# A change to a kernel

A Trainium2 kernel in raw Bass. Each change is traced through the code before it is run; then its result is given, and at the end why.

## The inputs

From the reference program:

~~~python
D_MODEL = 1024
BATCH = 1
SEQ = 256
DEPTH = 1
HEAD_DIM = 64
N_Q_HEADS = 8
N_KV_HEADS = 2
Q_PER_KV = N_Q_HEADS // N_KV_HEADS
ATTN_WIDTH = N_Q_HEADS * HEAD_DIM
KV_WIDTH = N_KV_HEADS * HEAD_DIM
WINDOW = 128
ATTN_BLOCK = WINDOW
ROPE_THETA = 10000.0
CONV_WIDTH = D_MODEL - ATTN_WIDTH
CONV_K = 3
IN_PROJ_WIDTH = ATTN_WIDTH + 2 * KV_WIDTH + 3 * CONV_WIDTH
SPLITS = (ATTN_WIDTH, ATTN_WIDTH + KV_WIDTH, ATTN_WIDTH + 2 * KV_WIDTH,
          ATTN_WIDTH + 2 * KV_WIDTH + CONV_WIDTH, ATTN_WIDTH + 2 * KV_WIDTH + 2 * CONV_WIDTH)
PEER_HEADS = 8
PEER_KEYS = 128
PEER_EXPERTS = PEER_KEYS * PEER_KEYS
PEER_TOPK = 16
PEER_QDIM = 256
PEER_HALF = PEER_QDIM // 2
PEER_CHUNK = 128
N_MOD = 6
EPS = 1e-6
NEG = -1e30
N_META = 16
S5_WIDTH = D_MODEL // 2
S5_GROUP = 16
S5_GROUPS = S5_WIDTH // S5_GROUP
S5_STATE = 64
DT_MIN = 1e-3
DT_MAX = 1e-1
M_HEADS = 4
M_DK = D_MODEL // 8
M_DV = D_MODEL // 4
M_QK_WIDTH = M_HEADS * M_DK
M_V_WIDTH = M_HEADS * M_DV
M_CHUNK = 64
def setup_inputs(seed=0):
    out = dict(first_inputs(seed))
    for name, value in second_inputs(seed + 1).items():
        if name != "x":
            out[name + "_2"] = value
    return out
def setup_inputs(seed=0):
    import zlib
    import numpy as np
    out = dict(_drawn_inputs(seed))
    spreads = {}
    factors = {'norm1_g': 6.857,
     'q_norm_g': 8.0,
     'k_norm_g': 8.0,
     'sinks': 64.0,
     'attn_out_g': 8.0,
     'conv_out_g': 8.0,
     'norm2_g': 8.0,
     'peer_wq': 3.906,
     'peer_subkeys': 3.933,
     'peer_u': 4.337,
     'peer_v': 3.873,
     'qk_conv_b_2': 8.0,
     's5_lambda_re_2': 64.0,
     's5_lambda_im_2': 58.248,
     's5_log_dt_2': 60.952,
     's5_b_re_2': 64.0,
     's5_b_im_2': 64.0,
     's5_c_re_2': 64.0,
     's5_c_im_2': 64.0,
     'm_norm_g_2': 7.803,
     'ln1_b_2': 2.681,
     'b_up_2': 4.607,
     'ln2_b_2': 2.759}
    for name, (base, spread) in spreads.items():
        noise = np.random.default_rng([zlib.crc32(name.encode()), seed]).standard_normal(out[name].shape)
        drawn = base * np.exp(spread * noise) if base else spread * noise
        out[name] = __import__('jax').numpy.asarray(drawn.astype(out[name].dtype))
    for name, factor in factors.items():
        out[name] = (out[name] * factor).astype(out[name].dtype)
    return out
~~~

## The kernel

This version passes the check below. Parts that the changes do not touch are left out, as marked.

~~~python
from contextlib import ExitStack
import math
import numpy as np
import concourse.bass as bass
from concourse import mybir
ALU = mybir.AluOpType
ACT = mybir.ActivationFunctionType
F32 = mybir.dt.float32
U32 = mybir.dt.uint32
I32 = mybir.dt.int32
X = mybir.AxisListType.X
P = 128
D = 1024
KD = D // P
SEQ = 256
TT = SEQ // P
META = 16
LEN = META + SEQ
HD = 64
NQ, NKV = 8, 2
QPK = NQ // NKV
AW = NQ * HD
QKW = (NQ + NKV) * HD
CW = D - AW
CT = CW // P
THETA = 10000.0
EPS = 1e-6
LN_EPS = 1e-5
NEG = -1e30
HEADS, KEYS, TOPK = 8, 128, 16
HP = 2 * HEADS
S5G, S5H, S5P = 32, 16, 64
SI = S5G * S5P // P
MH, DK, DV = 4, 128, 256
FF = 4 * D
ALPHA = 2.0 ** 0.25
LOWEST = -3.0e38
TWO_PI = 2.0 * math.pi
C1 = 6.28125
C2 = float(np.float32(np.round((TWO_PI - C1) * 2.0 ** 22) / 2.0 ** 22))
C3 = TWO_PI - C1 - C2
PI_IN = 3.1415925
RING = 3
CHUNK = 4096
GW = 12
STEPS = 8
NR = 6
ACC = 4
ROUTE = 2 * TOPK
EXPERTS = HEADS * TOPK
SUM_BANK = 2
WQ_AT = {4: 8, 6: 9, 8: 10, 10: 11, 20: 12, 24: 13, 28: 14, 32: 15}
SCORE_AT = {12: 2, 34: 3}
PACK = [("c", KD), ("conv_w", 3 * CT), ("conv_g", CT), ("b_uqk", 12), ("qk_w", 32), ("qk_b", 8),
        ("lam_re", SI), ("lam_im", SI), ("s5_d", 4), ("b_up", FF // P)]
PACK_AT, PACK_W = {}, 0
for _name, _w in PACK:
    PACK_AT[_name] = (PACK_W, PACK_W + _w)
    PACK_W += _w
U0, Q0, K0, V0, O0, IF0, GS0, GM0 = 0, 512, 1024, 1536, 2560, 3584, 3592, 4616
def plan():
    chunks, groups = [], []
    def add(name, w, c, n, k0=0, kt=KD, gs=()):
        chunks.append((name, w, k0, kt, c, n))
        groups.append(list(gs))
    def ada(lo, hi):
        for i in range(lo, hi):
            add("ada", "ada_w", 512 * i, 512, gs=[("ada", i)])
    ada(0, 4)
    add("in1", "w_in", 0, 512, gs=[("q1", t) for t in range(TT)])
    add("in1", "w_in", 512, 256, gs=[("kv1", t) for t in range(TT)])
    for j, nm in enumerate(("cb", "cc", "cu")):
        add("in1", "w_in", 768 + 512 * j, 512, gs=[(nm, m) for m in range(4)])
    ada(4, 12)
    for n in range(2):
        add("out1", "w_out", 512 * n, 512, gs=[("out1", TT * n + t) for t in range(TT)])
    for n in range(4):
        add("wq", "peer_wq", 512 * n, 512, gs=[("wq", 4 * n + m) for m in range(4)])
    by_tile = [(nm + str(t), m) for t in range(TT) for nm in ("u", "q2", "k2") for m in range(4)]
    for nm, c in (("u", U0), ("q2", Q0), ("k2", K0)):
        add("in2", "w_in_2", c, 512, gs=by_tile if nm == "k2" else [])
    for n in range(2):
        add("in2", "w_in_2", V0 + 512 * n, 512, gs=[("v2", 3 * n + t) for t in range(3)])
    for nm, c in (("o2", O0), ("gs", GS0), ("gm", GM0)):
        for n in range(2):
            add("in2", "w_in_2", c + 512 * n, 512, gs=[(nm, TT * n + t) for t in range(TT)])
    for n in range(2):
        add("glu", "s5_w_glu_2", D * n, D, kt=4, gs=[("glu", 4 * n + i) for i in range(4)])
    for n in range(2):
        add("mo", "m_w_out_2", 512 * n, 512, gs=[("mo", TT * n + t) for t in range(TT)])
# ... lines 91 to 97 left out
CHUNKS, GROUPS = plan()
LAST_USE = {i: gs[-1] for i, gs in enumerate(GROUPS) if gs}
LAST_WQ = max(i for i, c in enumerate(CHUNKS) if c[0] == "wq")
for _i, _nm in enumerate(("u1", "q21", "k21")):
    LAST_USE[LAST_WQ + 1 + _i] = (_nm, 3)
NARROW = {("wq", _i): (0, 1) for _i in range(8, HP)}
for _i in range(4):
    NARROW.update({("u0", _i): (6, 7), ("q20", _i): (6, 7), ("k20", _i): (0, 1)})
GROUP_BANK, GROUP_USE = {}, {}
# ... lines 107 to 116 left out
def build(nc, T, out):
    with ExitStack() as ctx:
        def sb(name, shape, dt=F32):
            return ctx.enter_context(nc.sbuf_tensor(name, shape, dt))
        def sem(name):
            return ctx.enter_context(nc.semaphore(name))
        def over(ap, axis, n):
            ap = ap.unsqueeze(axis)
            shape = list(ap.shape)
            shape[axis] = n
            return ap.broadcast_to(shape)
        ring = sb("weight_ring", [P, RING, CHUNK])
        xres = sb("xres", [P, TT, D])
        featT = sb("featT", [P, KD, LEN])
        hbuf = sb("hbuf", [P, TT, D])
        modr = sb("modr", [P, 6 * D])
        wk = sb("work", [P, 8704])
        G = sb("gathered", [P, GW * D])
# ... lines 135 to 140 left out
        iota_t = sb("iota_t", [P, LEN])
        iota16 = sb("iota16", [P, TOPK])
        zeros = sb("zeros", [P, P])
        rope_t = sb("rope_t", [P, 4, TT, HD // 2])
        inv_freq = sb("inv_freq", [P, HD // 2])
        uT = sb("uT", [P, 4, LEN])
        expert_idx = sb("expert_idx", [P, 2, ROUTE], U32)
        expert_gate = sb("expert_gate", [P, 2, ROUTE])
        bn = sb("bn", [P, TT, 2, 6])
        mv = sb("mean_var", [P, TT + 1, 2])
        dots = sb("dots", [P, TOPK])
        gel = sb("gel", [P, TOPK])
        wgt = sb("wgt", [P, TOPK])
        st = sb("stats", [P, 96])
        pos_i = sb("pos_i", [P, TT], I32)
# ... lines 156 to 161 left out
        psum = ctx.enter_context(nc.psum_tensor("psum", [P, 8, 512], F32))
        def pk(name):
            a, b = PACK_AT[name]
            return pack[:, a:b]
# ... lines 166 to 168 left out
        S = G[:, 3840:4864].rearrange("p (j k) -> p j k", j=QPK)
# ... lines 170 to 183 left out
        qpT = wk[:, 0:4096].rearrange("p (a t) -> p a t", a=HP)
        skT = wk[:, 4096:6144].rearrange("p (a k) -> p a k", a=HP)
        rt = wk[:, 6144:8704]
        cand = rt[:, 512:1024].rearrange("p (h n) -> p h n", h=2)
        onehot = rt[:, 1024:1536]
        vals = rt[:, 1536:1600].rearrange("p (a k) -> p a k", a=4)
        ids_u = rt[:, 1600:1664].bitcast(U32).rearrange("p (a k) -> p a k", a=4)
        ids_f = rt[:, 1664:1728].rearrange("p (h s k) -> p h s k", s=2, k=TOPK)
        top = rt[:, 1728:1760].rearrange("p (h k) -> p h k", h=2)
        pos_u = rt[:, 1760:1792].bitcast(U32).rearrange("p (h k) -> p h k", h=2)
        ab_u = rt[:, 1792:1856].bitcast(U32).rearrange("p (s n) -> p s n", s=2)
        ab_f = rt[:, 1856:1920].rearrange("p (s n) -> p s n", s=2)
        pick = rt[:, 1920:1984].rearrange("p (s n) -> p s n", s=2)
        rsm = rt[:, 1984:1988]
        sc = wk[:, 0:4096].rearrange("p (b t a k) -> p b t a k", b=4, t=TT, a=4)
        rows = G[:, :].rearrange("p (s n) -> p s n", s=NR)
        diag = modr[:, 0:D].rearrange("p (s n) -> p s n", s=8)
        peer_out = modr[:, D:2 * D]
        ln0_g, ln0_b = vec[:, 0:D], vec[:, D:2 * D]
        xmeta = wk[0:META, 4096:5120]
        bc_raw = wk[:, 5120:6144].rearrange("p (s i h) -> p s i h", s=4, i=SI)
        bb = wk[:, 6144:7168].rearrange("p (s i h) -> p s i h", s=4, i=SI)
        bd = wk[:, 7168:8192].rearrange("p (s n) -> p s n", s=2)
        s5c = wk[:, 8192:8448].rearrange("p (s i) -> p s i", s=16)
        s5k = wk[:, 8448:8464].bitcast(I32)
        turn_b = [mask[:, :, :].rearrange("p b (i n) -> p (b i) n", n=16),
                  rope_t[:, :, :, :].rearrange("p a t (i n) -> p (a t i) n", n=16)]
        turn_ang_a = wk[:, 0:544].rearrange("p (s i n) -> p s i n", s=2, i=SI)
        turn_ang_b = wk[:, 544:1056].rearrange("p (s i n) -> p s i n", s=2, i=SI)
        turn_k = wk[:, 1056:1328].bitcast(I32).rearrange("p (i n) -> p i n", i=SI)
        turn_kf = wk[:, 1328:1600].rearrange("p (i n) -> p i n", i=SI)
# ... lines 215 to 226 left out
        row_b = G[0:MH, 11392:12208].rearrange("p (s n) -> p s n", s=3)
        QW = 4 * LEN
        s5t = [wk[:, QW * i:QW * (i + 1)].rearrange("p (i n) -> p i n", i=4) for i in range(8)]
        PT = wk[:, 0:3072].rearrange("p (b h n) -> p b h n", b=3, h=MH)
        hm = wk[:, 3072:5120].rearrange("p (t n) -> p t n", t=TT)
        tmp2 = wk[:, 5120:7168].rearrange("p (t n) -> p t n", t=TT)
        ffT = wk[:, 0:8192].rearrange("p (k n) -> p k n", k=FF // P)
        m_norm, ln1_g, ln1_b = vec[:, 0:D], vec[:, D:2 * D], vec[:, 2 * D:3 * D]
        ln2_g, ln2_b = modr[:, 0:D], modr[:, D:2 * D]
        fin = G[:, 0:2048].rearrange("p (t n) -> p t n", t=TT)
        ring_full = [sem(f"ring_full{i}") for i in range(RING)]
        bank_full = [sem(f"bank_full{i}") for i in range(8)]
        bank_free = [sem(f"bank_free{i}") for i in range(8)]
        turned = sem("turned")
        turn_read = sem("turn_read")
        row_full = [sem(f"row_full{i}") for i in range(NR)]
        slot_free = [sem(f"slot_free{i}") for i in range(NR)]
        S_ = {}
        def flag(name):
            if name not in S_:
                S_[name] = sem(name)
            return S_[name]
        def group_wait(eng, name, i):
            g = (name, i)
            eng.wait_ge(bank_full[GROUP_BANK[g]], GROUP_USE[g] + 1)
        def bank_of(name, i):
            return psum[:, GROUP_BANK[(name, i)], :]
        def read_out(ins, name, i):
            ins.then_inc(bank_free[GROUP_BANK[(name, i)]], 1)
        block = ctx.enter_context(nc.Block())
        ss, sd, rs = (st[:, 2 * i:2 * i + 2] for i in range(3))
        qss, qrs = st[:, 12:32], st[:, 32:52]
# ... lines 259 to 280 left out
        turns += [("if", c, 0) for c in range(2)] + [("bd", c, 0) for c in range(2)]
        turns += [("ga", 0, 0), ("den", 0, 0)]
        for nm in ("hm", "mix", "hb"):
            turns += [(nm, t, q) for t in range(TT) for q in range(2)]
        turn_no = {u: n for n, u in enumerate(turns)}
        def turn_bank(*u):
            return psum[:, 4 + turn_no[u] % 2, :]
        def turn_wait(eng, *u):
            eng.wait_ge(turned, turn_no[u] + 1)
        def turn_read_wait(eng, *u):
            eng.wait_ge(turn_read, turn_no[u] + 1)
        def read_wait(eng, name, i):
            g = (name, i)
            eng.wait_ge(bank_free[GROUP_BANK[g]], GROUP_USE[g] + 1)
        def summed_wait(eng, t):
            e = EXPERTS * (t + 1) - 1
            eng.wait_ge(slot_free[e % NR], e // NR + 1)
        def tile_range(t):
            return (0 if t == 0 else META + P), META + (t + 1) * P
        def rowvec(name, lo, hi):
            return T[name][lo:hi].partition_broadcast(P)
        @block.sync
        def _(sp):
            for c, (_, w, k0, kt, col, n) in enumerate(CHUNKS):
                if c >= RING:
                    if c - RING in LAST_USE:
                        group_wait(sp, *LAST_USE[c - RING])
                    else:
                        sp.wait_ge(flag("down_used"), c - RING - (len(CHUNKS) - 8) + 1)
                dst = ring[:, c % RING, 0:kt * n].rearrange("p (k n) -> p k n", k=kt)
                src = T[w].rearrange("(k p) n -> p k n", p=P)[:, k0:k0 + kt, col:col + n]
                sp.dma_start(dst, src).then_inc(ring_full[c % RING], 16)
                if c == LAST_WQ + RING:
# ... lines 314 to 331 left out
        def _(pool):
# ... lines 333 to 337 left out
            pool.iota(iota_t[:, :], [[1, LEN]], base=0, channel_multiplier=0,
                      allow_small_or_imprecise_dtypes=True)
            pool.iota(iota16[:, :], [[1, TOPK]], base=0, channel_multiplier=0,
                      allow_small_or_imprecise_dtypes=True)
            for j in range(HD // 2):
                pool.memset(inv_freq[:, j:j + 1], float(np.float32(THETA) ** np.float32(-2.0 * j / HD)))
            pool.drain()
            pool.affine_select(out=ident[:, :], in_=ident[:, :], compare_op=ALU.not_equal, fill=1.0,
                               base=0, pattern=[[-1, P]], channel_multiplier=1)
            pool.affine_select(out=mask[:, 0, :], in_=mask[:, 0, :], compare_op=ALU.is_gt, fill=NEG,
                               base=0, pattern=[[1, P]], channel_multiplier=-1)
            pool.affine_select(out=mask[:, 1, :], in_=mask[:, 1, :], compare_op=ALU.is_ge, fill=NEG,
                               base=0, pattern=[[-1, P]], channel_multiplier=1)
            pool.affine_select(out=causal[:, :], in_=causal[:, :], compare_op=ALU.is_ge, fill=0.0,
                               base=0, pattern=[[1, P]], channel_multiplier=-1)
            pool.memset(eps_c, EPS)
            pool.memset(ln_eps_c, LN_EPS)
            pool.drain().then_inc(flag("consts"), 1)
            for e in range(TT * EXPERTS):
                r, k, slot = e // ROUTE, e % ROUTE, e % NR
                if k == 0:
                    pool.wait_ge(flag("idx_ready"), r + 1)
                if e >= NR:
                    pool.wait_ge(slot_free[slot], e // NR)
                pool.indirect_dma_start(
                    rows[:, slot, :], None, T["peer_uv"],
                    bass.IndirectOffsetOnAxis(ap=expert_idx[:, r % 2, k:k + 1], axis=0),
                ).then_inc(row_full[slot], 16)
            for t in range(3):
                for n in range(2):
                    read_wait(pool, "v2", 3 * n + t)
            pool.wait_ge(flag("in_bias2"), 64)
            pool.tensor_tensor(vtok[0:META, 0, :], vtok[0:META, 0, :], vec[0:META, 0:D], ALU.add)
            pool.tensor_tensor(vtok[:, 1:3, :], vtok[:, 1:3, :], over(vec[:, 0:D], 1, TT),
                               ALU.add).then_inc(flag("v_ready"), 1)
            for i, (nm, dst) in enumerate((("o2", otok), ("gs", gs), ("gm", gm))):
                for j in range(2 * TT):
                    read_wait(pool, nm, j)
                pool.tensor_tensor(dst, dst, over(vec[:, D * (i + 1):D * (i + 2)], 1, TT),
                                   ALU.add).then_inc(flag("gate_biased"), 1)
            pool.drain()
            pool.dma_start(m_norm, rowvec("m_norm_g_2", 0, D)).then_inc(flag("in_ln1"), 16)
            pool.dma_start(ln1_g, rowvec("ln1_g_2", 0, D)).then_inc(flag("in_ln1"), 16)
# ... lines 381 to 385 left out
        def _(pe):
            used = [0]
            def begin_turn(*u):
                if turn_no[u] >= 2:
                    pe.wait_ge(turn_read, turn_no[u] - 1)
                return turn_bank(*u)
            def transpose_tile(name, t, src, rows_=P, ready=None):
                for q in range(2):
                    bank = begin_turn(name, t, q)
                    if ready and q == 0:
                        pe.wait_ge(*ready)
                    for j in range(4):
                        k = 4 * q + j
                        last = pe.transpose(bank[:, j * rows_:(j + 1) * rows_],
                                            src[:, k * P:(k + 1) * P], ident[0:rows_, 0:rows_])
                    last.then_inc(turned, 1)
            def next_chunk():
                c = used[0]
                used[0] += 1
                pe.wait_ge(ring_full[c % RING], 16 * (c // RING + 1))
                kt, n = CHUNKS[c][3], CHUNKS[c][5]
                return ring[:, c % RING, 0:kt * n].rearrange("p (k n) -> p k n", k=kt)
            def group(name, i, lhs, rhs, kt, m, n):
                bank, use = GROUP_BANK[(name, i)], GROUP_USE[(name, i)]
                if use:
                    pe.wait_ge(bank_free[bank], use)
                for k in range(kt):
                    last = pe.matmul(psum[0:m, bank, 0:n], lhs(k), rhs(k),
                                     start=(k == 0), stop=(k == kt - 1))
                last.then_inc(bank_full[bank], 1)
            def by_token(name, i, t, w, src, n=512, col=0, kt=KD, base=0, m=P):
                group(name, i, lambda k: src[:, k, base + t * P:base + t * P + m],
                      lambda k: w[:, k, col:col + n], kt, m, n)
            def by_feature(name, i, w, m, lo, hi):
                group(name, i, lambda k: w[:, k, m * P:(m + 1) * P], lambda k: featT[:, k, lo:hi],
                      KD, P, hi - lo)
            def ada(i):
                w = next_chunk()
                group("ada", i, lambda k: crep[:, k, :], lambda k: w[:, k, :], KD, P, 512)
            pe.wait_ge(flag("crep_ready"), 1)
            pe.wait_ge(flag("consts"), 1)
            for i in range(4):
                ada(i)
            def tile_by_tile(name, src, ready, products, turn=None, before=None):
                w = {}
                units = 1 if turn else 2
                def tile(t):
                    if turn:
                        turn(t)
                    else:
                        transpose_tile(name, t, src[:, t, :], ready=(flag(ready), t + 1))
# ... lines 437 to 448 left out
            def two_chunks(nm):
                return [(nm, lambda t: t, 512), (nm, lambda t: TT + t, 512)]
            def first_chunk(name, ready, nm):
                w = next_chunk()
                transpose_tile(name, 0, hbuf[:, 0, :], ready=(flag(ready), 1))
                turn_read_wait(pe, name, 0, 1)
                for t in range(TT):
                    lo, hi = t * P, (t + 1) * P
                    for m in range(4):
# ... lines 458 to 463 left out
                        if t == 0 and m == 2:
                            transpose_tile(name, 1, hbuf[:, 1, :], ready=(flag(ready), 2))
                        if t:
                            last.then_inc(bank_full[bank], 1)
                    if t == 0:
                        turn_read_wait(pe, name, 1, 1)
            tile_by_tile("h1", hbuf, "h1_ready", [("q1", lambda t: t, 512), ("kv1", lambda t: t, 256)])
            for nm in ("cb", "cc", "cu"):
                w = next_chunk()
# ... lines 473 to 523 left out
            def turn_attention(t):
                bank = begin_turn("m", t, 0)
                pe.wait_ge(flag("attn_normed"), t + 1)
                for j in range(4):
                    last = pe.transpose(bank[:, j * P:(j + 1) * P], attn[:, t, j * P:(j + 1) * P],
                                        ident[:, :])
                last.then_inc(turned, 1)
            tile_by_tile("m", None, None, two_chunks("out1"), turn=turn_attention,
                         before="conv_merged")
            def score_step(b):
                for a in range(4 * b, 4 * b + 4):
                    read_wait(pe, "wq", a)
                for t in range(TT):
                    bank = begin_turn("sc", t, b)
                    for j in range(4):
                        last = pe.matmul(bank[:, j * KEYS:(j + 1) * KEYS],
                                         qpT[:, 4 * b + j, t * P:(t + 1) * P], skT[:, 4 * b + j, :],
                                         start=True, stop=True)
                    last.then_inc(turned, 1)
            first_chunk("h2", "h2_ready", "wq")
            pe.wait_ge(flag("in_sk"), 16)
            score_step(0)
            w = next_chunk()
            for m in range(4):
                by_feature("wq", 4 + m, w, m, 0, SEQ)
            score_step(1)
            def sum_expert(e):
                slot = e % NR
                pe.wait_ge(flag("diag_full"), e + 1)
                for half in range(2):
                    mm = pe.matmul(psum[:, SUM_BANK + half, :], diag[:, e % 8, :],
                                   rows[:, slot, D + 512 * half:D + 512 * (half + 1)],
                                   start=(e % EXPERTS == 0), stop=(e % EXPERTS == EXPERTS - 1))
                    mm.then_inc((flag("diag_free"), slot_free[slot])[half], 1)
            in2_chunks = {}
            def tile_columns(nm, t):
                if t == 0:
                    in2_chunks[nm] = next_chunk()
                lo, hi = tile_range(t)
                for m in range(4):
                    by_feature(nm + str(t), m, in2_chunks[nm], m, lo, hi)
            for m in range(4, 8):
                read_wait(pe, "wq", m)
            wq_w = {}
            for e in range(EXPERTS):
                sum_expert(e)
                if e in WQ_AT:
                    a = WQ_AT[e]
                    if a % 4 == 0:
# ... lines 573 to 576 left out
            pe.wait_ge(flag("sum_read"), 1)
            for e in range(EXPERTS):
                sum_expert(EXPERTS + e)
                if e == 40:
                    transpose_tile("meta", 0, xmeta, rows_=META, ready=(flag("meta_ready"), 1))
                    transpose_tile("h0", 0, hbuf[:, 0, :], ready=(flag("h0_ready"), 1))
                    turn_read_wait(pe, "h0", 0, 1)
                if e == 44:
# ... lines 585 to 593 left out
            tile_columns("k2", 0)
            transpose_tile("h0", 1, hbuf[:, 1, :], ready=(flag("h0_ready"), 2))
            turn_read_wait(pe, "h0", 1, 1)
            for nm in ("u", "q2", "k2"):
# ... lines 598 to 625 left out
            def s5_out(q):
                pe.wait_ge(flag("state_ready"), q + 1)
                for i in range(4):
                    for c in range(2):
                        last = pe.matmul(psum[32 * i:32 * i + 32, 6, 0:SEQ], cd[:, c, 4 * q + i, :],
                                         s5t[4 + c][:, i, META:LEN], start=(c == 0), stop=(c == 1))
                last.then_inc(flag("y_full"), 1)
# ... lines 633 to 662 left out
            def glu(z, n, w):
                for t in range(TT):
                    by_token("glu", 4 * z + 2 * n + t, t, w, gyT, col=512 * n, kt=4)
            pe.wait_ge(flag("gy_ready"), 4)
            w = next_chunk()
# ... lines 668 to 687 left out
            def key_tiles(t):
                return [(b, META if b == 0 else P) for b in range(t + 2)]
# ... lines 690 to 722 left out
            for n in range(8):
                w = next_chunk()
                pe.wait_ge(flag("ff_ready"), n + 1)
                for t in range(TT):
                    for half in range(2):
                        for k in range(4):
                            last = pe.matmul(psum[:, 4 + 2 * t + half, :],
                                             ffT[:, 4 * n + k, t * P:(t + 1) * P],
                                             w[:, k, 512 * half:512 * (half + 1)],
                                             start=(n == 0 and k == 0), stop=(n == 7 and k == 3))
                    if n == 7 and t == 0:
# ... lines 734 to 736 left out
        def _(act):
            def load(dst, src, name):
                act.dma_start(dst, src).then_inc(flag(name), 16)
# ... lines 740 to 749 left out
            def root(dst, src, n, eps, name):
                act.activation(dst, src, ACT.Sqrt, scale=1.0 / n, bias=eps).then_inc(flag(name), 1)
            def row_root(src, t, scratch, n, name):
                act.activation(scratch, src, ACT.Square, accum_out=ss[:, t:t + 1])
                act.drain()
                root(sd[:, t:t + 1], ss[:, t:t + 1], n, eps_c, name)
                act.drain()
# ... lines 757 to 761 left out
            act.activation(rope_t[:, 0:2, :, :], rope_t[:, 0:2, :, :], ACT.Sin).then_inc(
                flag("rope_tab"), 1)
            def read_turn(dst, src, *u, func=None, **kw):
                turn_wait(act, *u)
                ins = act.activation(dst, src, func, **kw) if func else act.copy(dst, src)
                ins.then_inc(turn_read, 1)
            def to_features(name, t, lo, width=P):
                for q in range(2):
                    src = turn_bank(name, t, q)[:, 0:4 * width].rearrange("p (j n) -> p j n", j=4)
                    read_turn(featT[:, 4 * q:4 * q + 4, lo:lo + width], src, name, t, q)
            def read_group(dst, name, i, n=512, m=P, func=None, **kw):
                group_wait(act, name, i)
                src = bank_of(name, i)[0:m, 0:n]
                ins = act.activation(dst, src, func, **kw) if func else act.copy(dst, src)
                read_out(ins, name, i)
# ... lines 777 to 801 left out
            def read_attention(t):
                src = turn_bank("m", t, 0).rearrange("p (j n) -> p j n", j=4)
                read_turn(featT[:, 0:4, t * P:(t + 1) * P], src, "m", t, 0)
# ... lines 805 to 824 left out
            def read_scores(b):
                turn_wait(act, "sc", TT - 1, b)
                for t in range(TT):
                    src = turn_bank("sc", t, b).rearrange("p (a k) -> p a k", a=4)
                    read_turn(sc[:, b, t, :, :], src, "sc", t, b)
            def softmax_exp(r):
                act.wait_ge(flag("top_shifted"), r + 1)
                act.activation(top, top, ACT.Exp).then_inc(flag("top_exp"), 1)
# ... lines 833 to 838 left out
            def turn_tables():
                act.wait_ge(flag("turn_args"), 1)
                act.activation(turn_a, turn_ang_a, ACT.Sin)
                act.activation(turn_b[0], turn_ang_b[:, 0, :, :], ACT.Sin)
                act.activation(turn_b[1], turn_ang_b[:, 1, :, :], ACT.Sin).then_inc(flag("turn_tab"), 1)
            def weigh_expert(e):
                r, k, col = e // ROUTE, e % ROUTE, e % TOPK
                act.wait_ge(flag("dot_ready"), e + 1)
                act.activation(gel[:, col:col + 1], dots[:, col:col + 1], ACT.Gelu_apprx_tanh)
                act.drain()
                if k == 0:
                    act.wait_ge(flag("gate_ready"), r + 1)
                act.activation(wgt[:, col:col + 1], gel[:, col:col + 1], ACT.Copy,
                               scale=expert_gate[:, r % 2, k:k + 1])
                act.drain()
                if e >= 8:
                    act.wait_ge(flag("diag_free"), e - 7)
                act.activation(diag[:, e % 8, :], ident[:, :], ACT.Copy,
                               scale=wgt[:, col:col + 1]).then_inc(flag("diag_full"), 1)
            def ln_root(t, name, rows_=P, at=None):
                act.wait_ge(flag(name + "_var"), t + 1)
                at = t if at is None else at
                act.activation(sd[0:rows_, t:t + 1], mv[0:rows_, at, 1:2], ACT.Sqrt,
                               bias=ln_eps_c[0:rows_, :]).then_inc(flag(name + "_sd"), 1)
            def read_columns(nm, t, m):
                lo, hi = tile_range(t)
                if nm == "u":
                    dst = uT[:, m, lo:hi]
                else:
                    dst = qk_in[:, (0 if nm == "q2" else 4) + m, 3 + lo:3 + hi]
                at = 4 * ("u", "q2", "k2").index(nm) + m
                group_wait(act, nm + str(t), m)
                read_out(act.activation(dst, bank_of(nm + str(t), m)[:, 0:hi - lo], ACT.Identity,
                                        bias=pk("b_uqk")[:, at:at + 1]), nm + str(t), m)
            for e in range(EXPERTS):
                weigh_expert(e)
                if e - 1 in WQ_AT:
                    a = WQ_AT[e - 1]
                    read_group(qpT[:, a, :], "wq", a, n=SEQ)
                if e - 1 in SCORE_AT:
                    read_scores(SCORE_AT[e - 1])
                if e % ROUTE == 12:
                    softmax_exp(e // ROUTE + 1)
            for e in range(EXPERTS):
                weigh_expert(EXPERTS + e)
                if e == 26:
                    act.wait_ge(flag("me_var"), 1)
# ... lines 886 to 893 left out
                if e in (61, 63, 65, 67):
                    read_columns("q2", 0, (e - 61) // 2)
                if e % ROUTE == 12 and e < 3 * ROUTE:
                    softmax_exp(4 + e // ROUTE + 1)
                if e == 76:
                    act.wait_ge(flag("in_dt"), 16)
# ... lines 900 to 923 left out
            def s5_read(q):
                if q:
                    act.wait_ge(flag("state_ready"), q)
                for i in range(4):
                    for c in range(2):
                        act.wait_ge(flag("bu_full"), 8 * q + 2 * i + c + 1)
                        act.copy(s5t[6 + c][:, i, :], psum[:, 6 + c, 0:LEN]).then_inc(flag("bu_read"), 1)
            def gelu_y(q):
                act.wait_ge(flag("y_read"), q + 1)
                act.activation(gyT[:, q, :], gyT[:, q, :], ACT.Gelu_apprx_tanh).then_inc(
                    flag("gy_ready"), 1)
            def read_tokens(name, dst):
                for n in range(2):
                    for t in range(TT):
                        read_group(dst[:, t, 512 * n:512 * (n + 1)], name, TT * n + t)
# ... lines 939 to 975 left out
            def read_glu(z):
                for n in range(2):
                    for t in range(TT):
                        dst = (xres, tmp2)[z][:, t, 512 * n:512 * (n + 1)]
                        read_group(dst, "glu", 4 * z + 2 * n + t, func=(None, ACT.Sigmoid)[z])
            read_glu(0)
            read_turn(dens, turn_bank("den", 0, 0)[:, 0:2 * MH], "den", 0, 0)
# ... lines 983 to 1000 left out
        def _(dve):
            def tt(o, a, b, op):
                return dve.tensor_tensor(o, a, b, op)
            def ts(o, a, s1, s2=None, op0=ALU.mult, op1=None):
                if op1 is None:
                    return dve.tensor_scalar(o, a, s1, None, op0)
                return dve.tensor_scalar(o, a, s1, s2, op0, op1)
            def stt(o, a, s, b, op0=ALU.mult, op1=ALU.add):
                return dve.scalar_tensor_tensor(out=o, in0=a, scalar=s, in1=b, op0=op0, op1=op1)
            def reduced_rest(dst, k_f, quarter=0):
                stt(dst, k_f, -C2, dst)
                dve.drain()
                stt(dst, k_f, -C3, dst)
                dve.drain()
                ts(dst, dst, 0.5 * math.pi * quarter, PI_IN, ALU.add, ALU.min)
                dve.drain()
                return ts(dst, dst, -PI_IN, None, ALU.max)
            def reduce_angle(dst, ang, k_i, k_f, quarter=0):
                ts(k_i, ang, 1.0 / TWO_PI, 0.25 * quarter, ALU.mult, ALU.add)
                dve.drain()
                dve.tensor_copy(k_f, k_i)
                dve.drain()
                stt(dst, k_f, -C1, ang)
                dve.drain()
                return reduced_rest(dst, k_f, quarter)
            def inverse_root(name, t, rows_=P):
                dve.wait_ge(flag(name + "_sd"), t + 1)
                dve.reciprocal(rs[0:rows_, t:t + 1], sd[0:rows_, t:t + 1])
                dve.drain()
# ... lines 1030 to 1044 left out
            def add_mod(i):
                group_wait(dve, "ada", i)
                if i == 0:
                    dve.wait_ge(flag("in_mod"), 16)
                if i == 4:
                    dve.wait_ge(flag("in_mod2"), 16)
                sl = modr[:, 512 * i:512 * (i + 1)]
                read_out(tt(sl, sl, bank_of("ada", i), ALU.add), "ada", i)
# ... lines 1053 to 1062 left out
            def modulated(t, gain, shift, name):
                stt(hbuf[:, t, :], xres[:, t, :], rs[:, t:t + 1], gain, ALU.mult, ALU.mult)
                dve.drain()
                tt(hbuf[:, t, :], hbuf[:, t, :], shift, ALU.add).then_inc(flag(name), 1)
            for t in range(TT):
                modulated(t, A1, shift1, "h1_ready")
# ... lines 1069 to 1128 left out
            def merge_convolution():
                turn_read_wait(dve, "css", 0, 0)
                dve.reciprocal(css, css)
                dve.drain()
                for m in range(CT):
                    last = stt(featT[:, CT + m, 0:SEQ], cy[:, m, :], pk("conv_g")[:, m:m + 1], css,
                               ALU.mult, ALU.mult)
                last.then_inc(flag("conv_merged"), 1)
            def attention_norm(t):
                inverse_root("at", t)
                if t == 0:
                    dve.wait_ge(flag("in_vec2"), 32)
                stt(attn[:, t, :], attn[:, t, :], rs[:, t:t + 1], attn_g, ALU.mult,
                    ALU.mult).then_inc(flag("attn_normed"), 1)
# ... lines 1143 to 1197 left out
            def route_piece(r, i):
# ... lines 1199 to 1215 left out
                elif i == 5:
                    v4 = vals.rearrange("p (h s) k -> p h s k", s=2)
                    c4 = cand.rearrange("p h (a b) -> p h a b", a=TOPK)
                    tt(c4, over(v4[:, :, 0, :], 3, TOPK), over(v4[:, :, 1, :], 2, TOPK), ALU.add)
                    dve.tensor_copy(ids_f.rearrange("p h s k -> p (h s) k"), ids_u)
                elif i == 6:
# ... lines 1222 to 1236 left out
                elif i == 11:
                    tt(top, top, over(rsm[:, 0:2], 2, TOPK),
                       ALU.subtract).then_inc(flag("top_shifted"), 1)
                    pf = pos_u.rearrange("p h k -> p (h k)")
                    ts(ab_u[:, 0, :], pf, 4, None, ALU.logical_shift_right)
                    ts(ab_u[:, 1, :], pf, TOPK - 1, None, ALU.bitwise_and)
                elif i == 12:
                    dve.tensor_copy(ab_f, ab_u)
                elif i in (13, 16):
                    oh = onehot.rearrange("p (n a) -> p n a", a=TOPK)
                    tt(oh, over(ab_f[:, (i - 13) // 3, :], 2, TOPK), over(iota16[:, :], 1, ROUTE),
                       ALU.is_equal)
                elif i in (14, 17):
                    oh4 = onehot.rearrange("p (h j a) -> p h j a", h=2, a=TOPK)
                    tt(oh4, oh4, over(ids_f[:, :, (i - 14) // 3, :], 2, TOPK), ALU.mult)
                elif i in (15, 18):
                    oh = onehot.rearrange("p (n a) -> p n a", a=TOPK)
                    dve.tensor_reduce(pick[:, (i - 15) // 3, :], oh, X, ALU.add)
                elif i == 19:
                    stt(expert_idx[:, r % 2, :], pick[:, 0, :], float(KEYS),
                        pick[:, 1, :]).then_inc(flag("idx_ready"), 1)
                    dve.wait_ge(flag("top_exp"), r + 1)
                    dve.tensor_reduce(rsm[:, 2:4], top, X, ALU.add)
                elif i == 20:
                    dve.reciprocal(rsm[:, 2:4], rsm[:, 2:4])
                elif i == 21:
                    tt(expert_gate[:, r % 2, :].rearrange("p (h k) -> p h k", h=2), top,
                       over(rsm[:, 2:4], 2, TOPK), ALU.mult).then_inc(flag("gate_ready"), 1)
            ROUTE_PIECES = 22
            def dot_expert(e):
                slot, col, t = e % NR, e % TOPK, e // EXPERTS
                dve.wait_ge(row_full[slot], 16 * (e // NR + 1))
                dve.tensor_tensor_reduce(rows[:, slot, 0:D], rows[:, slot, 0:D], hbuf[:, t, :], 1.0,
                                         0.0, ALU.mult, ALU.add, dots[:, col:col + 1])
                dve.drain().then_inc(flag("dot_ready"), 1)
                r, k = e // ROUTE, e % ROUTE
                if r + 1 < STEPS and k < ROUTE_PIECES:
                    route_piece(r + 1, k)
            for i in range(ROUTE_PIECES):
                route_piece(0, i)
                dve.drain()
            def variance(src, t, name, rows_=P, at=None):
                at = t if at is None else at
                if src is not None:
                    for half in range(2):
                        dve.bn_stats(bn[0:rows_, t, half, :], src[:, 512 * half:512 * (half + 1)])
                dve.drain()
                dve.bn_aggr(mv[0:rows_, at, :], bn[0:rows_, t, :, :]).then_inc(flag(name + "_var"), 1)
            def normalise(dst, src, t, g, b, name, ready=None, rows_=P, at=None):
                at = t if at is None else at
                dve.drain()
                stt(dst, src, mv[0:rows_, at, 0:1], g, ALU.subtract, ALU.mult)
                inverse_root(name, t, rows_)
                last = stt(dst, dst, rs[0:rows_, t:t + 1], b)
                if ready:
                    last.then_inc(flag(ready), 1)
            def read_sum(t):
                summed_wait(dve, t)
                for half in range(2):
                    sl = slice(512 * half, 512 * (half + 1))
                    last = tt(peer_out[:, sl], psum[:, SUM_BANK + half, :], gate2[:, sl], ALU.mult)
                last.then_inc(flag("sum_read"), 1)
            def second_input(t):
                dve.drain()
                tt(xres[:, t, :], xres[:, t, :], peer_out, ALU.add)
                dve.drain()
                variance(xres[:, t, :], t, "l0")
                normalise(hbuf[:, t, :], xres[:, t, :], t, ln0_g, ln0_b, "l0", "h0_ready")
            def first_tile_input(i):
                if i == 0:
                    tt(xres[:, 0, :], xres[:, 0, :], peer_out, ALU.add)
                elif i == 1:
                    dve.wait_ge(flag("in_ln0"), 48)
                    for half in range(2):
                        dve.bn_stats(bn[0:META, 1, half, :], xmeta[:, 512 * half:512 * (half + 1)])
                elif i == 2:
                    for half in range(2):
                        dve.bn_stats(bn[:, 0, half, :], xres[:, 0, 512 * half:512 * (half + 1)])
                    dve.bn_aggr(mv[0:META, TT, :], bn[0:META, 1, :, :]).then_inc(flag("me_var"), 1)
                elif i == 3:
# ... lines 1317 to 1319 left out
                elif i == 5:
                    stt(hbuf[:, 0, :], xres[:, 0, :], mv[:, 0, 0:1], ln0_g, ALU.subtract, ALU.mult)
                elif i == 6:
                    dve.wait_ge(flag("me_sd"), 1)
# ... lines 1324 to 1328 left out
                elif i == 8:
                    stt(hbuf[:, 0, :], hbuf[:, 0, :], rs[:, 0:1], ln0_b).then_inc(flag("h0_ready"), 1)
            lre, lim = pk("lam_re"), pk("lam_im")
            def s5_arguments():
# ... lines 1333 to 1345 left out
            def s5_factors():
# ... lines 1347 to 1351 left out
                dve.drain()
                ts(lbr, lbr, -1.0, None, ALU.add)
                dve.drain()
                tt(ta, lbr, lre, ALU.mult)
# ... lines 1356 to 1383 left out
            def s5_matrices():
# ... lines 1385 to 1397 left out
                dve.drain().then_inc(flag("bd_ready"), 1)
            for e in range(EXPERTS):
                dot_expert(e)
            for e in range(EXPERTS):
                dot_expert(EXPERTS + e)
                if e == 1:
                    read_sum(0)
# ... lines 1405 to 1431 left out
                def prod(o, ca, cb):
                    tt(o.rearrange("p i (a b) -> p i a b", b=16), over(turn_a[:, ca, r, :], 3, 16),
                       over(turn_b[cb][:, r, :], 2, 17), ALU.mult)
# ... lines 1435 to 1470 left out
            def s5_y(q):
                dve.wait_ge(flag("y_full"), q + 1)
                stt(gyT[:, q, :], uT[:, q, META:LEN], pk("s5_d")[:, q:q + 1],
                    psum[:, 6, 0:SEQ]).then_inc(flag("y_read"), 1)
# ... lines 1475 to 1518 left out
            for p_ in parts:
                last = ts(p_, p_, 0.0, None, ALU.min)
            last.then_inc(flag("E_args"), 1)
            dve.wait_ge(flag("E_exp"), 1)
# ... lines 1523 to 1580 left out
            for t in range(TT):
# ... lines 1582 to 1588 left out
                dve.drain().then_inc(flag("mix_ready"), 1)
            def residual(src, t, half):
                sl = slice(512 * half, 512 * (half + 1))
                last = stt(xres[:, t, sl], hbuf[:, t, sl], ALPHA, src)
                dve.drain()
                dve.bn_stats(bn[:, t, half, :], xres[:, t, sl])
                return last
            for t in range(TT):
                for n in range(2):
                    i = TT * n + t
                    group_wait(dve, "wo", i)
                    read_out(residual(bank_of("wo", i), t, n), "wo", i)
                variance(None, t, "l1")
                normalise(hbuf[:, t, :], xres[:, t, :], t, ln1_g, ln1_b, "l1", "hb_ready")
            for n in range(8):
                read_wait(dve, "up", 4 * n + 3)
# ... lines 1605 to 1609 left out
            for t in range(TT):
                dve.wait_ge(*((flag("down_first"), 1) if t == 0 else (flag("down_used"), 8)))
                for half in range(2):
                    residual(psum[:, 4 + 2 * t + half, :], t, half)
                variance(None, t, "l2")
                normalise(fin[:, t, :], xres[:, t, :], t, ln2_g, ln2_b, "l2", "fin_ready")
def kernel(**inputs):
    import concourse.bacc as _bacc
    from concourse.bass_utils import run_bass_kernel_spmd as _run
    A = {n: np.ascontiguousarray(a) for n, a in inputs.items()}
    def cols(v, n):
        return v.reshape(n, P).T
    def state(a):
        return np.moveaxis(a.reshape((SI, P) + a.shape[2:]), 0, 1)
    b_in, w_in2 = A["b_in_2"].reshape(-1), A["w_in_2"][0]
    given = {
        "c": cols(A["c"].reshape(-1), KD),
        "conv_w": np.moveaxis(A["conv_w"][0].reshape(3, CT, P), 2, 0).reshape(P, -1),
        "conv_g": cols(A["conv_out_g"].reshape(-1), CT),
        "b_uqk": cols(b_in[U0:V0], 12),
        "qk_w": np.moveaxis(A["qk_conv_w_2"][0].reshape(4, 8, P), 2, 0).reshape(P, -1),
        "qk_b": cols(A["qk_conv_b_2"].reshape(-1), 8),
        "lam_re": state(A["s5_lambda_re_2"][0]),
        "lam_im": state(A["s5_lambda_im_2"][0]),
        "s5_d": cols(A["s5_d_2"].reshape(-1), 4),
        "b_up": cols(A["b_up_2"].reshape(-1), FF // P),
    }
    c_re, c_im = (np.swapaxes(A[n][0], 1, 2) for n in ("s5_c_re_2", "s5_c_im_2"))
    host = {
        "pack": np.concatenate([given[n] for n, _ in PACK], axis=1),
        "positions": A["positions"].reshape(TT, P).T,
        "x": A["x"].reshape(SEQ, D),
        "subkeys": np.moveaxis(A["peer_subkeys"][0].reshape(HP, KEYS, P), 2, 0),
        "w_if": np.moveaxis(w_in2[:, IF0:IF0 + 2 * MH].reshape(KD, P, 2 * MH), 1, 0),
        "b_if": b_in[IF0:IF0 + 2 * MH].reshape(2, MH).T,
        "log_dt": np.repeat(A["s5_log_dt_2"].reshape(SI, 2).T, S5P, axis=0),
        "s5_bc": np.stack([state(A["s5_b_re_2"][0]), state(A["s5_b_im_2"][0]), state(c_re),
                           state(c_im)], axis=1),
        "meta_tokens_2": A["meta_tokens_2"],
    }
    host["peer_uv"] = np.concatenate([A["peer_u"][0], A["peer_v"][0]], axis=1)
    for n in ("ada_w", "w_in", "w_out", "peer_wq", "w_in_2", "s5_w_glu_2",
              "m_w_out_2", "w_o_2", "w_up_2", "w_down_2"):
        host[n] = A[n][0]
    for n in ("ada_b", "norm1_g", "norm2_g", "q_norm_g", "k_norm_g", "sinks", "attn_out_g", "b_in_2",
              "m_norm_g_2", "ln0_g_2", "ln0_b_2", "ln1_g_2", "ln1_b_2", "ln2_g_2", "ln2_b_2"):
        host[n] = A[n].reshape(-1)
    nc = _bacc.Bacc("TRN2", target_bir_lowering=False, num_devices=1)
    arrays, T = {}, {}
    for n, a in host.items():
        a = np.ascontiguousarray(a)
        arrays[f"in_{n}_dram"] = a
        T[n] = nc.dram_tensor(f"in_{n}_dram", a.shape, mybir.dt.from_np(a.dtype),
                              kind="ExternalInput").ap()
    out = nc.dram_tensor("out_0_dram", (SEQ, D), F32, kind="ExternalOutput").ap()
    build(nc, T, out)
    r = _run(nc, [arrays], core_ids=[0])
    return r.results[0]["out_0_dram"].reshape(1, SEQ, D)
~~~

## The check

Each version is built for the chip and then run in the instruction-level simulator with its race detector on. The run must end, and the outputs must be finite and agree with the reference within bounds. A version can fail by a data race, a semaphore race, a deadlock, NaN or inf, wrong values, a read of memory that it has not written, or a refusal by the build. The simulator fills memory that was never written with NaN and refuses most reads of bytes that still belong to an earlier tile. The race detector takes semaphore waits and drains, with what follows from them, as order. Queue order serves between TensorE's matmuls and transposes, except in the row-tile case below; on another engine it does not order a compute instruction's write after an earlier compute instruction's read, whatever the distance. It also counts as data races, when nothing orders them, two engines on one PSUM bank and 32-partition quadrant, reads included; two matmuls from different row tiles of one tiling mode into one bank and quadrant; and two Pool instructions in which different Q7 cores both read or both write the same 16 partitions, the cores being counted from each operand's start partition. A wait on an engine's compute instruction covers its earlier compute instructions. Most reads of SBUF or PSUM bytes last written under another tensor's name are refused, padding included.

## Change 1, to the kernel above

~~~diff
--- before.py
+++ after.py
@@ -44,7 +44,8 @@
 CHUNK = 4096
 GW = 12
 STEPS = 8
-NR = 6
+NU = 5
+NV = 7
 ACC = 4
 ROUTE = 2 * TOPK
 EXPERTS = HEADS * TOPK
@@ -196,7 +197,8 @@
         pick = rt[:, 1920:1984].rearrange("p (s n) -> p s n", s=2)
         rsm = rt[:, 1984:1988]
         sc = wk[:, 0:4096].rearrange("p (b t a k) -> p b t a k", b=4, t=TT, a=4)
-        rows = G[:, :].rearrange("p (s n) -> p s n", s=NR)
+        rows = G[:, :].rearrange("p (s n) -> p s n", s=NU + NV)
+        u_rows, v_rows = rows[:, 0:NU, :], rows[:, NU:NU + NV, :]
         diag = modr[:, 0:D].rearrange("p (s n) -> p s n", s=8)
         peer_out = modr[:, D:2 * D]
         ln0_g, ln0_b = vec[:, 0:D], vec[:, D:2 * D]
@@ -239,8 +241,8 @@
         bank_free = [sem(f"bank_free{i}") for i in range(8)]
         turned = sem("turned")
         turn_read = sem("turn_read")
-        row_full = [sem(f"row_full{i}") for i in range(NR)]
-        slot_free = [sem(f"slot_free{i}") for i in range(NR)]
+        u_full = [sem(f"u_full{i}") for i in range(NU)]
+        v_full = [sem(f"v_full{i}") for i in range(NV)]
         S_ = {}
         def flag(name):
             if name not in S_:
@@ -293,8 +295,7 @@
             g = (name, i)
             eng.wait_ge(bank_free[GROUP_BANK[g]], GROUP_USE[g] + 1)
         def summed_wait(eng, t):
-            e = EXPERTS * (t + 1) - 1
-            eng.wait_ge(slot_free[e % NR], e // NR + 1)
+            eng.wait_ge(flag("expert_summed"), EXPERTS * (t + 1))
         def tile_range(t):
             return (0 if t == 0 else META + P), META + (t + 1) * P
         def rowvec(name, lo, hi):
@@ -353,16 +354,29 @@
             pool.memset(eps_c, EPS)
             pool.memset(ln_eps_c, LN_EPS)
             pool.drain().then_inc(flag("consts"), 1)
-            for e in range(TT * EXPERTS):
-                r, k, slot = e // ROUTE, e % ROUTE, e % NR
+            def gather_u(e):
+                r, k, slot = e // ROUTE, e % ROUTE, e % NU
                 if k == 0:
                     pool.wait_ge(flag("idx_ready"), r + 1)
-                if e >= NR:
-                    pool.wait_ge(slot_free[slot], e // NR)
+                if e >= NU:
+                    pool.wait_ge(flag("dot_ready"), e - NU + 1)
                 pool.indirect_dma_start(
-                    rows[:, slot, :], None, T["peer_uv"],
+                    u_rows[:, slot, :], None, T["peer_u"],
                     bass.IndirectOffsetOnAxis(ap=expert_idx[:, r % 2, k:k + 1], axis=0),
-                ).then_inc(row_full[slot], 16)
+                ).then_inc(u_full[slot], 16)
+            def gather_v(e):
+                r, k, slot = e // ROUTE, e % ROUTE, e % NV
+                if e >= NV:
+                    pool.wait_ge(flag("expert_summed"), e - NV + 1)
+                pool.indirect_dma_start(
+                    v_rows[:, slot, :], None, T["peer_v"],
+                    bass.IndirectOffsetOnAxis(ap=expert_idx[:, r % 2, k:k + 1], axis=0),
+                ).then_inc(v_full[slot], 16)
+            gather_u(0)
+            for e in range(TT * EXPERTS):
+                if e + 1 < TT * EXPERTS:
+                    gather_u(e + 1)
+                gather_v(e)
             for t in range(3):
                 for n in range(2):
                     read_wait(pool, "v2", 3 * n + t)
@@ -548,13 +562,14 @@
                 by_feature("wq", 4 + m, w, m, 0, SEQ)
             score_step(1)
             def sum_expert(e):
-                slot = e % NR
+                slot = e % NV
+                pe.wait_ge(v_full[slot], 16 * (e // NV + 1))
                 pe.wait_ge(flag("diag_full"), e + 1)
                 for half in range(2):
                     mm = pe.matmul(psum[:, SUM_BANK + half, :], diag[:, e % 8, :],
-                                   rows[:, slot, D + 512 * half:D + 512 * (half + 1)],
+                                   v_rows[:, slot, 512 * half:512 * (half + 1)],
                                    start=(e % EXPERTS == 0), stop=(e % EXPERTS == EXPERTS - 1))
-                    mm.then_inc((flag("diag_free"), slot_free[slot])[half], 1)
+                mm.then_inc(flag("expert_summed"), 1)
             in2_chunks = {}
             def tile_columns(nm, t):
                 if t == 0:
@@ -852,7 +867,7 @@
                                scale=expert_gate[:, r % 2, k:k + 1])
                 act.drain()
                 if e >= 8:
-                    act.wait_ge(flag("diag_free"), e - 7)
+                    act.wait_ge(flag("expert_summed"), e - 7)
                 act.activation(diag[:, e % 8, :], ident[:, :], ACT.Copy,
                                scale=wgt[:, col:col + 1]).then_inc(flag("diag_full"), 1)
             def ln_root(t, name, rows_=P, at=None):
@@ -1264,9 +1279,9 @@
                        over(rsm[:, 2:4], 2, TOPK), ALU.mult).then_inc(flag("gate_ready"), 1)
             ROUTE_PIECES = 22
             def dot_expert(e):
-                slot, col, t = e % NR, e % TOPK, e // EXPERTS
-                dve.wait_ge(row_full[slot], 16 * (e // NR + 1))
-                dve.tensor_tensor_reduce(rows[:, slot, 0:D], rows[:, slot, 0:D], hbuf[:, t, :], 1.0,
+                slot, col, t = e % NU, e % TOPK, e // EXPERTS
+                dve.wait_ge(u_full[slot], 16 * (e // NU + 1))
+                dve.tensor_tensor_reduce(u_rows[:, slot, :], u_rows[:, slot, :], hbuf[:, t, :], 1.0,
                                          0.0, ALU.mult, ALU.add, dots[:, col:col + 1])
                 dve.drain().then_inc(flag("dot_ready"), 1)
                 r, k = e // ROUTE, e % ROUTE
@@ -1647,8 +1662,7 @@
                            state(c_im)], axis=1),
         "meta_tokens_2": A["meta_tokens_2"],
     }
-    host["peer_uv"] = np.concatenate([A["peer_u"][0], A["peer_v"][0]], axis=1)
-    for n in ("ada_w", "w_in", "w_out", "peer_wq", "w_in_2", "s5_w_glu_2",
+    for n in ("ada_w", "w_in", "w_out", "peer_wq", "peer_u", "peer_v", "w_in_2", "s5_w_glu_2",
               "m_w_out_2", "w_o_2", "w_up_2", "w_down_2"):
         host[n] = A[n][0]
     for n in ("ada_b", "norm1_g", "norm2_g", "q_norm_g", "k_norm_g", "sinks", "attn_out_g", "b_in_2",
~~~

### Trace

1. The diff, hunk by hunk.
   - Constants: `NR = 6` becomes `NU = 5`, `NV = 7`.
   - View: `rows` has 12 slots of `G`; `u_rows` is slots 0-4, `v_rows` slots 5-11.
   - Semaphores: `row_full`, `slot_free` go; `u_full` (5) and `v_full` (7) come.
   - `summed_wait` waits on `expert_summed`.
   - Pool: `gather_u` and `gather_v`, u one expert ahead, from `peer_u` and `peer_v`.
   - PE `sum_expert`: waits on `v_full`, reads `v_rows`, one increment of `expert_summed`.
   - ACT: the diag wait moves from `diag_free` to `expert_summed`.
   - DVE `dot_expert`: waits on `u_full`, works in `u_rows`.
   - Host: `peer_uv` is replaced by two tables.

2. Shapes. `G` is `[P, GW * D]`, 12288 columns. `rows` over 12 slots gives 1024 columns each: u at 0-5119, v at 5120-12287. The PE slice `512 * half:512 * (half + 1)` ends at 1024, exactly the slot. The tables were joined on axis 1 to fill rows of 2048, so each is 1024 wide, and `A[n][0]` in the host loop is the same array as the former `A["peer_u"][0]`. Axis 0 of each has the same experts, so the indices stay in bounds. No SBUF is added. Semaphores: 12 plus `diag_free` out, 12 plus `expert_summed` in.

3. Slot reuse in u. `gather_u(e)` waits for `dot_ready` >= e-4. For e=5 (slot 0) that is 1, given by `dve.drain().then_inc(flag("dot_ready"), 1)` after dot 0, so both the read and the in-place write of slot 0 have ended. For e=100: >= 96, dot 95, slot 0 again. For e=255: >= 251, dot 250, slot 0. The reuse is ordered by its own wait.

4. Slot reuse in v. `gather_v(7)` waits for `expert_summed` >= 1, sum 0. `gather_v(100)` waits for 94, sum 93; 100%7 = 2 = 93%7. `gather_v(255)` waits for 249, sum 248; both slot 3. The increment sits on the half 1 matmul. Does it cover half 0? The Trainium skill's TensorE page has matmuls start and complete in program order, so yes.

5. Can two DMAs share one full-semaphore in flight, which the DMA page warns about? `gather_u(5)` needs dot 0, which waited `u_full[0]` >= 16; so only one increment of 16 is pending. Last on slot 0: e=255 waits 16*52 = 832. For v, `gather_v(7)` needs sum 0, which waited `v_full[0]` >= 16; e=255 waits 16*37 = 592. Each wait has exactly one DMA that can meet it.

6. Is the v data present before PE reads it? Formerly `diag_full` implied it through the dot's wait on a joint row. Now the dot proves only u. The added `pe.wait_ge(v_full[slot], 16 * (e // NV + 1))` stands before both matmuls, and that closes it.

7. Diag ring, 8 slots. ACT for e=8 waits `expert_summed` >= 1, sum 0; for e=255, >= 248, sum 247, and 255%8 = 247%8 = 7. The old `diag_free` was on half 0; the new increment is later and both readers of the slot are covered.

8. `expert_idx` has two halves, and v gathers read it later than u gathers. Could DVE overwrite round r-1's half while `gather_v(32r-1)` still reads it? The write is piece 19, after dot 32r+19. Take r=1: dot 51 waited for `gather_u(51)`, issued on Pool after `gather_v(49)`, which had waited for `expert_summed` >= 43. Sum 42 had waited for its v row, and PE's earlier sums waited for theirs, so v gathers 0-42 are complete. Round 0 ends at 31. The margin is 11 experts, through waits and completions alone.
   `gather_v(32)` reads round 1 indices without its own `idx_ready` wait; `gather_u(32)` on the same Pool queue waited for `idx_ready` >= 2 before. `gather_v(0)` likewise follows `gather_u(0)`.

9. How far can DVE now run ahead? Dot e follows `gather_u(e)`, issued after `gather_v(e-2)`, which waits for `expert_summed` >= e-8, sum e-9. The old distance was 6; the new one is 9. What leaned on 6?
   - `dots` has 16 columns. Dot 16 overwrites column 0; it implies sum 7, whose `diag_full` came after ACT's read of column 0. Ordered.
   - `expert_gate`, piece 21 at dot 32r+21, implies sum 32r+12; the half it overwrites was last read for 32r-1. Ordered.
   - `sc[:, 2]` is filled by ACT after weigh 13. Round 2's pieces begin after dot 32, implying weigh 23, later on ACT. `sc[:, 3]` comes after weigh 35; round 3 begins after dot 64, implying weigh 55. Ordered even without the hidden waits of `route_piece`.
   - `gel` and `wgt` are ACT's alone, with drains between.

10. Deadlock by the u-first order? `gather_v(e)` stands behind `gather_u(e+1)`, which needs dot e-4. Sum e needs dot e anyway through `diag_full`, so nothing stronger is asked. At a round edge, `gather_v(31)` stands behind `idx_ready` >= 2, raised after dot 19. Dots 20-31 need `gather_u` up to 31, issued before `gather_u(32)`. Piece 19 then waits `top_exp` 2, from ACT after weigh 12. Weigh 12 needs `expert_summed` >= 5, hence v rows 0-4; `gather_v(4)` is behind `gather_u(5)`, needing only dot 0. No cycle. The last trip, e=255, skips u and issues `gather_v(255)`.

11. The tile edge. PE before expert 128 waits `sum_read` 1. DVE reads the sums after dot 129, with `expert_summed` >= 128. `gather_u(129)` is behind `gather_v(127)`, needing 121 sums: no need for sum 128. `gather_v(127)` needs `gather_u(128)` with `idx_ready` 5, raised at dot 115. PE can finish 127, and banks 2 and 3 are not rewritten before `sum_read`.
    PE stalls after sum 168 for `h0_ready`. DVE may now reach dot 177 where formerly 174, so the pause has more room, not less. ACT's `me_var` step after weigh 154 needs sum 146, reachable before that stall.

12. Other users of `G`. Before the gathers, the old first six covered all of `G` behind `idx_ready` 1; the new first five u gathers and first seven v gathers cover the same bytes behind the same value. Afterwards, `summed_wait(1)` requires 256, which implies every v row through PE and every u row through `diag_full` and dots. The following PE groups also stand after sum 255, so ACT's copies of their results are ordered. The uses of `G` defined in lines 215 to 226, and the DVE lines after the loop, are left out; a user ordered only by the last dot and lying in an old u half cannot be excluded from the print.

13. Operand legality. The dot still has two SBUF inputs starting at partition 0. The v matmul writes 512 fp32 columns, one bank. The gathers write SBUF rows of 1024 on the Pool queue. More are outstanding, 12 instead of 6, each with half the bytes; the hang page warns of the Pool descriptor carveout.

14. Weighing. No printed line yields a fault. The riskiest new access is the v gather's later read of `expert_idx`, closed by `pool.wait_ge(flag("expert_summed"), e - NV + 1)` ahead of the next u gather, with PE's `v_full` wait behind it. What remains is a hidden `G` user that relied on the former split. The forecast is a pass.

Verdict before the run: it passes the check (chance of passing: 89 in 100).

### Result

The version passed the check. It also gave the right result on a Trainium2 chip.

## Why change 1 passed

A near version failed with a data race:

~~~text
RaceCondition: Single-core race (core 0)
WRITE(modr) without proper synchronization with prior op READ(modr) which is PE instruction #554, but this WRITE is only synchronized with PE instructions through #553.
Prior Instruction I-3021 :  PE Matmult out=[dt.float32@psum_set+1536:[[4096, 128], [1, 512]]] in=[dt.float32@gathered_set+11776:[[12288, 128], [1, 512]], dt.float32@modr_set+640:[[6144, 128], [1, 128]]] start_tensor_calc=False stop_tensor_calc=False tile_size=(128, 128) tile_position=(0, 0)  update:S[v_free6]++1
[cut]
~~~

From that version to this one:

~~~diff
--- before.py
+++ after.py
@@ -244,5 +244,4 @@
         u_full = [sem(f"u_full{i}") for i in range(NU)]
         v_full = [sem(f"v_full{i}") for i in range(NV)]
-        v_free = [sem(f"v_free{i}") for i in range(NV)]
         S_ = {}
         def flag(name):
@@ -297,6 +296,5 @@
             eng.wait_ge(bank_free[GROUP_BANK[g]], GROUP_USE[g] + 1)
         def summed_wait(eng, t):
-            e = EXPERTS * (t + 1) - 1
-            eng.wait_ge(v_free[e % NV], e // NV + 1)
+            eng.wait_ge(flag("expert_summed"), EXPERTS * (t + 1))
         def tile_range(t):
             return (0 if t == 0 else META + P), META + (t + 1) * P
@@ -370,5 +368,5 @@
                 r, k, slot = e // ROUTE, e % ROUTE, e % NV
                 if e >= NV:
-                    pool.wait_ge(v_free[slot], e // NV)
+                    pool.wait_ge(flag("expert_summed"), e - NV + 1)
                 pool.indirect_dma_start(
                     v_rows[:, slot, :], None, T["peer_v"],
@@ -572,5 +570,5 @@
                                    v_rows[:, slot, 512 * half:512 * (half + 1)],
                                    start=(e % EXPERTS == 0), stop=(e % EXPERTS == EXPERTS - 1))
-                    mm.then_inc((flag("diag_free"), v_free[slot])[half], 1)
+                mm.then_inc(flag("expert_summed"), 1)
             in2_chunks = {}
             def tile_columns(nm, t):
@@ -870,5 +868,5 @@
                 act.drain()
                 if e >= 8:
-                    act.wait_ge(flag("diag_free"), e - 7)
+                    act.wait_ge(flag("expert_summed"), e - 7)
                 act.activation(diag[:, e % 8, :], ident[:, :], ACT.Copy,
                                scale=wgt[:, col:col + 1]).then_inc(flag("diag_full"), 1)
~~~

The easiest break is the reuse of a `diag` slot. Both matmuls of `sum_expert(e)` read `diag[:, e % 8, :]`, so ACT may overwrite it only after the half 1 matmul. Here `mm.then_inc(flag("expert_summed"), 1)` sits on half 1 and ACT waits `e - 7`. The PSUM page has matmuls complete in program order, so this covers both readers.

The near version put `diag_free` on half 0 and `v_free` on half 1, while ACT waited only `diag_free`. In the message, modr+640 is diag slot 5, and gathered+11776 is v slot 6, columns 512 onward: a half 1 matmul, expert 13 or one 56k later. It updates `v_free6`. The order reaches #553, likely its half 0 partner; the write is likely ACT's `diag` activation, which the message does not name.

The same split stood in the kernel before the change. There weigh e needed dot e, whose joint row was gathered after `slot_free` of expert e-6, a half 1 increment, so e-8 was covered. With split gathers, `gather_u(e)` comes after `gather_v(e-2)`, which waits for expert e-9, so half 1 of e-8 is uncovered. The rule comes from the code and the message: a wait on a compute instruction's increment covers that instruction and its engine's earlier compute instructions, not its successor.

The trace in hindsight. Step 7 decided it: it placed the old `diag_free` on half 0 and showed that the new increment covers both readers. Step 9 recounted correctly the look-ahead from 6 to 9, the very growth that removes the old cover of e-8, though it did not list `diag` among the things that leaned on 6. Step 12 rested on left-out lines for the other users of `G`; the pass settles that doubt for the simulator, and the reported chip result was right too. The order of `expert_idx` in step 8 and the freedom from deadlock in step 10 hold in the printed code and agree with the run.

To carry over. When a joint gather is split so that one engine may run further ahead, recount every ring that the old look-ahead covered, and check that the increment which frees a slot sits on the last instruction reading it or on a later compute instruction or drain of its engine, or that another wait covers that reader.
